# A change to a kernel

A Trainium2 kernel in raw Bass. Each change is traced through the code before it is run; then its result is given, and at the end why.

## The inputs

From the reference program:

~~~python
D_MODEL = 1024
BATCH = 1
SEQ = 128
DEPTH = 2
DEC_BATCH = 1
DEC_SEQ = 256
PAST_LEN = 128
GRID_W = 64
HA = 4
DHA = 64
A_W = HA * 2 * DHA
POOL_WINDOWS = (2, 4, 8, 16)
POOL_G = 4
POOL_GC = 128
POOL_W = POOL_G * POOL_GC
HC = 8
KVC = 2
REPC = HC // KVC
DHC = 64
WINDOW = 128
C_W = HC * DHC
N_BRANCH = 3
BRANCH_W = 512
QBLK = 128
SPLITS = (A_W, A_W, A_W, POOL_W, C_W, KVC * DHC, KVC * DHC)
IN_W = sum(SPLITS)
ROPE_BASE = 10000.0
ROT_HALF = 32
D_FF = 2816
N_EXP = 8
TOP_K = 2
D_FF_E = 1408
N_DENSE = (DEPTH + 1) // 2
N_MOE = DEPTH // 2
EPS = 1e-6
NEG_INF = -1e30
kernel_name = "hybrid_diffusion_prefix_step"
F32 = jnp.float32
_drawn_inputs = setup_inputs
def setup_inputs(seed: int = 0) -> dict:
    key = jax.random.key(seed)
    ks = iter(jax.random.split(key, 40))
    def nrm(shape, scale=1.0):
        return jax.random.normal(next(ks), shape, F32) * scale
    def gain(shape):
        return 1.0 + nrm(shape, 0.05)
    D = D_MODEL
    return {
        "x_prompt": nrm((BATCH, SEQ, D)),
        "x_sample": nrm((DEC_BATCH, DEC_SEQ, D)),
        "cache_diff_k": nrm((DEC_BATCH, DEPTH, PAST_LEN, HA, 2, DHA)),
        "cache_diff_v": nrm((DEC_BATCH, DEPTH, PAST_LEN, HA, 2 * DHA)),
        "cache_win_k": nrm((DEC_BATCH, DEPTH, PAST_LEN, KVC, DHC)),
        "cache_win_v": nrm((DEC_BATCH, DEPTH, PAST_LEN, KVC, DHC)),
        "c": nrm((DEC_BATCH, D)),
        "c_ctx": nrm((D,)),
        "w_ada": nrm((DEPTH, D, 6 * D), 0.5 * D ** -0.5),
        "b_ada": nrm((DEPTH, 6 * D), 0.01),
        "norm1_g": gain((DEPTH, D)),
        "norm2_g": gain((DEPTH, D)),
        "w_in": nrm((DEPTH, D, IN_W), D ** -0.5),
        "w_gate": nrm((DEPTH, D, N_BRANCH * D), D ** -0.5),
        "lam_p": nrm((DEPTH, 4, DHA), 0.1),
        "subln_g": gain((DEPTH, 2 * DHA)),
        "w_pool": nrm((DEPTH, POOL_G, POOL_GC, POOL_GC), POOL_GC ** -0.5),
        "pool_scale": gain((DEPTH, POOL_W)),
        "sink": nrm((DEPTH, HC), 0.5),
        "w_branch": nrm((DEPTH, N_BRANCH, BRANCH_W, D), BRANCH_W ** -0.5),
        "w_out": nrm((DEPTH, D, D), D ** -0.5),
        "w_ff_gate": nrm((N_DENSE, D, D_FF), D ** -0.5),
        "w_ff_up": nrm((N_DENSE, D, D_FF), D ** -0.5),
        "w_ff_down": nrm((N_DENSE, D_FF, D), D_FF ** -0.5),
        "w_router": nrm((N_MOE, D, N_EXP), D ** -0.5),
        "w_ex_gate": nrm((N_MOE, N_EXP, D, D_FF_E), D ** -0.5),
        "w_ex_up": nrm((N_MOE, N_EXP, D, D_FF_E), D ** -0.5),
        "w_ex_down": nrm((N_MOE, N_EXP, D_FF_E, D), D_FF_E ** -0.5),
        "final_g": gain((D,)),
    }
def setup_inputs(seed=0):
    import zlib
    import numpy as np
    out = dict(_drawn_inputs(seed))
    spreads = {}
    factors = {'cache_win_k': 3.122,
     'cache_win_v': 3.073,
     'b_ada': 2.898,
     'subln_g': 4.454,
     'pool_scale': 4.079,
     'sink': 22.681,
     'norm2_g': 2.674}
    for name, (base, spread) in spreads.items():
        noise = np.random.default_rng([zlib.crc32(name.encode()), seed]).standard_normal(out[name].shape)
        drawn = base * np.exp(spread * noise) if base else spread * noise
        out[name] = __import__('jax').numpy.asarray(drawn.astype(out[name].dtype))
    for name, factor in factors.items():
        out[name] = (out[name] * factor).astype(out[name].dtype)
    return out
~~~

## The kernel

This version passes the check below. Parts that the changes do not touch are left out, as marked.

~~~python
import math
from contextlib import ExitStack
import numpy as np
import concourse.bass as bass
from concourse import mybir
F32 = mybir.dt.float32
F32R = mybir.dt.float32r
ALU = mybir.AluOpType
ACT = mybir.ActivationFunctionType
X = mybir.AxisListType.X
P = 128
D = 1024
KD = D // P
DEPTH = 2
BLK = 3
# ... lines 16 to 31 left out
MAX_TASKS = N_EXP + (2 * T - 1) // (P + 1)
# ... lines 33 to 97 left out
    before = (q[:, None] < q[None, :]).astype(np.float32)
# ... lines 99 to 105 left out
SLOT_COLS = 2 * P + BLK
def prefix_step_kernel(nc, a, outs, const):
    y_prompt, y_sample, new_dk, new_dv, new_wk, new_wv = outs
    ctx = ExitStack()
    with ctx:
# ... lines 111 to 119 left out
        def sem(name):
            return ctx.enter_context(nc.semaphore(name))
# ... lines 122 to 142 left out
        ones = place("ones", [P])
# ... lines 144 to 161 left out
        posq = place("posq", [BLK, MAX_TASKS + 2])
# ... lines 163 to 191 left out
        lamprod = at("lamprod", 256, gbuf_at + 3072, shape=[DEPTH * 2, DHA])
        xtok = at("xtok", BLK * D, scratch_at, shape=[BLK, D])
        poolm = at("poolm", POOL_COLS, scratch_at, shape=[4, T + 2 * P])
        hidhi = at("hidhi", KF * T, shared, F32R, [KF, T])
        hidlo = at("hidlo", KF * T, shared + KF * T * 4, F32R, [KF, T])
        sil = at("sil", 2 * T, shared + 2 * KF * T * 4, shape=[2, T])
        val = at("val", 2 * T, shared + 2 * KF * T * 4 + 3072, shape=[2, T])
        mraw = [raw[:, j, :] for j in range(RING)] + [
            at(f"mraw{j}", SLOT, shared + 4 * SLOT * j)[:, :] for j in range(MRAW - RING)]
        rows = at("rows", 3 * D, shared + 4 * SLOT * (MRAW - RING), shape=[3, D])
        h2tok = at("h2tok", BLK * D, hhi_at, shape=[BLK, D])
        xtok2 = at("xtok2", BLK * D, hlo_at, shape=[BLK, D])
        moe_at = hhi_at
        xgh = at("xgh", D, moe_at, F32R, [KD, P])
        xgl = at("xgl", D, moe_at + 4 * D, F32R, [KD, P])
        xrow = at("xrow", D, moe_at + 8 * D)
        ymax = at("ymax", BLK * D, moe_at, shape=[BLK, D])
        ymin = at("ymin", BLK * D, scratch_at, shape=[BLK, D])
        esil = at("esil", 512, oraw_at)
        lrow = at("lrow", T, oraw_at)
        ysq = at("ysq", D, oraw_at + 5632)
        evalu = at("evalu", 512, oraw_at + 2048)
        gat = at("gat", T, oraw_at + 4096, shape=[BLK, P])
        ehh = at("ehh", KF * P, oraw_at + 5632, F32R, [KF, P])
        ehl = at("ehl", KF * P, oraw_at + 5632 + 4 * KF * P, F32R, [KF, P])
        NQ = MAX_TASKS + 2
        owner = at("owner", NQ * N_EXP, gbuf_at + 1536, shape=[NQ, N_EXP])
        by_task = at("by_task", BLK * NQ * N_EXP, gbuf_at + 1536 + 4 * NQ * N_EXP, shape=[BLK, NQ, N_EXP])
        slotc_at = gbuf_at + 1536 + 4 * (BLK + 1) * NQ * N_EXP
        slotc = at("slotc", SLOT_COLS, slotc_at)
        tk_at = slotc_at + (4 * SLOT_COLS + 31) // 32 * 32
        tk = at("tk", 6 * NQ, tk_at, shape=[6, NQ])
        rowx_at = tk_at + (24 * NQ + 31) // 32 * 32
        rowx = at("rowx", 2 * BLK * N_EXP, rowx_at, shape=[2, BLK, N_EXP])
        assert rowx_at + 8 * BLK * N_EXP <= oraw_at
        assert 5632 + 8 * KF * P <= 3 * 4 * 4 * T and 4 * SLOT * (MRAW - RING) + 12 * D <= top[0] - shared
        ssum = at("ssum", 2 * T, olo_at, shape=[2, T])
        rcmp = at("rcmp", 2 * BLK * 64, gbuf_at, shape=[2, BLK, 64])
        rope_t = at("rope_t", 512, oraw_at, shape=[2, 256])
        assert top[0] <= sb_end, (top[0], sb_end)
        assert shared + 2 * KF * T * 4 + 6144 <= sb_end
        ident = cst[:, 0:P]
        mask = cst[:, C_MASK:C_ROPE].rearrange("p (i k) -> p i k", i=2)
        rope = cst[:, C_ROPE:C_TRI].rearrange("p (b c i) -> p b c i", b=2, c=2)
        tri = cst[:, C_TRI:C_POOL]
        ps = ctx.enter_context(nc.psum_tensor("ps", [P, 8, 512], F32))
        def pair(g):
            return ps[:, 2 * g:2 * g + 2, 0:T]
        raw_in = [sem(f"raw_in{j}") for j in range(RING)]
        hi_done, lo_done, mm_done = sem("hi_done"), sem("lo_done"), sem("mm_done")
        ada_row, ada_turned, ada_read = sem("ada_row"), sem("ada_turned"), sem("ada_read")
        early_in = [sem(f"early_in{j}") for j in range(EARLY)]
        x_in, const_in, mods_ready = sem("x_in"), sem("const_in"), sem("mods_ready")
        res_done, half_done, down_m = sem("res_done"), sem("half_done"), sem("down_m")
        rstd_ready, rms_bc = sem("rstd_ready"), sem("rms_bc")
        init_in, ones_set = sem("init_in"), sem("ones_set")
        x_tr, x_ev, v_tr, v_ev = sem("x_tr"), sem("x_ev"), sem("v_tr"), sem("v_ev")
        sil_zeroed, silc_ready, pick_ready = sem("sil_zeroed"), sem("silc_ready"), sem("pick_ready")
        sqs_done, mod_done = sem("sqs_done"), sem("mod_done")
        sq_done, ssq_done, xn_done, hf_done = sem("sq_done"), sem("ssq_done"), sem("xn_done"), sem("hf_done")
        h_ready = sem("h_ready")
        first_high, first_ready = sem("first_high"), sem("first_ready")
        win_evac, rope_done, tr_done, tr_evac = sem("win_evac"), sem("rope_done"), sem("tr_done"), sem("tr_evac")
        proj_block = sem("proj_block")
        layer_in = [sem(f"layer_in{l}") for l in range(DEPTH)]
        poolm_in, kv_out = sem("poolm_in"), sem("kv_out")
        pool_mm, pool_ev, pooly_mm = sem("pool_mm"), sem("pool_ev"), sem("pooly_mm")
        s_done, nmax_done, e_done, p_done = sem("s_done"), sem("nmax_done"), sem("e_done"), sem("p_done")
        tp_done, pt_evac, pv_done, o_evac = sem("tp_done"), sem("pt_evac"), sem("pv_done"), sem("o_evac")
        osq_done, oss_done, on_done = sem("osq_done"), sem("oss_done"), sem("on_done")
        orec_done, ospread_done = sem("orec_done"), sem("ospread_done")
        oh_done, o_ready = sem("oh_done"), sem("o_ready")
        gate_evac, merge_done, merge_read = sem("gate_evac"), sem("merge_done"), sem("merge_read")
        merge_top = sem("merge_top")
        mh_done, merged_ready = sem("mh_done"), sem("merged_ready")
        rt_done, sel_ready = sem("rt_done"), sem("sel_ready")
        mraw_in = [sem(f"mraw_in{j}") for j in range(MRAW)]
        h2_tr, h2_ev, h2_out, slotc_in, pos_mm = sem("h2_tr"), sem("h2_ev"), sem("h2_out"), sem("slotc_in"), sem("pos_mm")
        x2_tr, x2_ev, g2_tr, g2_ready = sem("x2_tr"), sem("x2_ev"), sem("g2_tr"), sem("g2_ready")
# ... lines 271 to 276 stand in the diff
        row_ready, ymin_in = sem("row_ready"), [sem(f"ymin_in{b}") for b in range(BLK)]
        ymax_in = [sem(f"ymax_in{b}") for b in range(BLK)]
        fin_x, fin_sq, fin_std, fin_y = sem("fin_x"), sem("fin_sq"), sem("fin_std"), sem("fin_y")
        sil_done, hid_done, unit_done = sem("sil_done"), sem("hid_done"), sem("unit_done")
        y_out = sem("y_out")
        h2d = nc.dram_tensor("h2d", [T, D], F32).ap()
        g2d = nc.dram_tensor("g2d", [KD, 2 * P], F32).ap()
        yd = nc.dram_tensor("yd", [MAX_TASKS * P, D], F32).ap()
        chain_v, chain_u, chain_m = sem("chain_v"), sem("chain_u"), sem("chain_m")
        rms_done, orms_done = sem("rms_done"), sem("orms_done")
        lam_done, lam_sums, chain_p = sem("lam_done"), sem("lam_sums"), sem("chain_p")
        rt_sub, rt_exp, wrout_in = sem("rt_sub"), sem("rt_exp"), sem("wrout_in")
        pool_step, down_step = sem("pool_step"), sem("down_step")
        n_init = 5 + 3 + 2
        def gate_slot(l, o, half, j):
            return BASE[l] + N_WIN + 6 * o + 3 * half + j + sum(ADA_SLOTS[2 * l + 2:2 * l + 2 + min(o, 2)])
        def branch_slot(l, o, half):
            return gate_slot(l, o, half, 2)
        def out_slot(l, j):
            return gate_slot(l, 3, 0, 0) + j
        def ada_slot(phase, i):
            if phase == 0:
                return i
            if phase == 1:
                return ADA_SLOTS[0] + 3 + RING * i
            l, kind = (phase - 2) // 2, (phase - 2) % 2
            return gate_slot(l, kind + 1, 0, 0) - ADA_SLOTS[phase] + i
        def win_slot(l, s):
            if l or s >= N_WIN:
                return BASE[l] + s
            return ADA_SLOTS[0] + s + (max(s, 1) - 1) // 2
        of_ada = {ada_slot(phase, i) for phase in range(6) for i in range(ADA_SLOTS[phase])}
        def raw_turn(n):
            return n // RING + 1 - sum(m <= n and m % RING == n % RING for m in EARLY_BUF)
        def ada_raw(n):
            return early[:, EARLY_BUF[n], :] if n in EARLY_BUF else raw[:, n % RING, :]
        def last_user(n, unless):
            return max([m for m in range(n % RING, n, RING) if m not in unless], default=-1)
        def early_wait(n):
            return 32 * (1 + sum(m < n and EARLY_BUF[m] == EARLY_BUF[n] for m in EARLY_BUF))
        def ada_turn(phase):
            return phase + GROUPS
        def split_count(n):
            return n - sum(x < n for x in of_ada)
        def evac_turn(l, u, b):
            return WIN_INC * l + 3 * u + b + 1 - (u > KV_C)
        def block_turn(l, u, b):
            return 2 * (len(PROJ) - 1) * l + 2 * (u - (u > KV_C)) + b + 1
        def gate_pair(l, n):
            return (n - gate_slot(l, 0, 0, 0)) % 2
        def proj_out(u):
            return ps[:, 3 * (u % 2):3 * (u % 2) + 3, 0:PROJ[u][1]]
        def turned_banks(ti):
            if ti % 2 == 0:
                return (0, 1) if ti in (0, 4) else (3, 4)
            return (2, 6) if ti in (1, 5) else (5, 6)
        def sum_bank(i):
            return 0 if i == 2 else 4
        def raw_wait(eng, n, more=0):
            if n in EARLY_BUF:
                eng.wait_ge(early_in[EARLY_BUF[n]], early_wait(n))
            else:
                eng.wait_ge(raw_in[n % RING], more + 32 * raw_turn(n))
        block = ctx.enter_context(nc.Block())
        @block.sync
        def _(sp):
            def halves(n, dst, src, axis_cols=None):
                prior = last_user(n, EARLY_BUF)
                if n in EARLY_BUF:
                    prior = max([m for m in EARLY_BUF if m < n and EARLY_BUF[m] == EARLY_BUF[n]], default=-1)
                if prior in of_ada:
                    sp.wait_ge(mm_done, prior + 1)
                elif prior >= 0:
                    sp.wait_ge(lo_done, split_count(prior + 1))
                for i in range(2):
                    sp.dma_start(dst[i], src[i]).then_inc(early_in[EARLY_BUF[n]] if n in EARLY_BUF else
                                                          raw_in[n % RING], 16)
            def k_by_cols(n, w, k, c0, width):
                d = ada_raw(n)[:, 0:k * width].rearrange("p (k c) -> p k c", k=k)
# ... lines 356 to 391 left out
            for l in range(DEPTH):
# ... lines 393 to 406 left out
                if l == 0:
                    n0 = UNITS_AT[l]
                    with sp.Fori(0, N_HALF) as u:
                        w = [x.rearrange("(k p) c -> p k c", p=P) for x in (
                            a["w_ff_gate"][0][:, bass.ds(u * F_U, F_U)], a["w_ff_up"][0][:, bass.ds(u * F_U, F_U)],
                            a["w_ff_down"][0][bass.ds(u * F_U, F_U), :])]
# ... lines 413 to 416 left out
            def expert(e):
                return [a[f"w_ex_{x}"][0, e].rearrange("(k p) c -> p k c", p=P) if isinstance(e, int) else
                        a[f"w_ex_{x}"][0, bass.ds(e, 1)].rearrange("e (k p) c -> p (e k) c", p=P)
# ... lines 420 to 441 left out
            with sp.Fori(0, last) as q:
                w, after = [expert(sp.value_load(tasks[0:1, bass.ds(i, 1)], min_val=0, max_val=N_EXP - 1))
# ... lines 444 to 447 left out
            w = expert(sp.value_load(tasks[0:1, bass.ds(last, 1)], min_val=0, max_val=N_EXP - 1))
# ... lines 449 to 456 left out
        def _(pool):
            pool.memset(epsc[:, :], EPS)
            pool.memset(ones[:, :], 1.0).then_inc(ones_set, 1)
# ... lines 460 to 486 left out
            pool.dma_start(slotc[:, :], const[:, C_SLOT:C_SLOT + SLOT_COLS]).then_inc(slotc_in, 16)
# ... lines 488 to 497 left out
            def gather(n, col):
                pool.indirect_dma_start(xrow[:, :], None, h2d, bass.IndirectOffsetOnAxis(ap=idxi[:, col:col + 1], axis=0)
                                        ).then_inc(xr_in, 16)
            def store(q):
                pool.wait_ge(ya_ev, q + 2)
                pool.wait_ge(yv_ev, q + 2)
                pool.dma_start(yd[bass.ds(q * P, P), :], ysb[:, :]).then_inc(yd_out, 16)
# ... lines 505 to 517 left out
            for b in range(BLK):
                pool.indirect_dma_start(ymin[:, b, :], None, yd, bass.IndirectOffsetOnAxis(ap=rowi[:, 0, b:b + 1], axis=0)
# ... lines 520 to 523 left out
            for b in range(BLK):
                pool.indirect_dma_start(ymax[:, b, :], None, yd, bass.IndirectOffsetOnAxis(ap=rowi[:, 1, b:b + 1], axis=0)
                                        ).then_inc(ymax_in[b], 16)
        @block.tensor
        def _(pe):
# ... lines 529 to 558 left out
            def mean_squares(i):
# ... lines 560 to 562 left out
                for n, part in enumerate(parts):
# ... lines 564 to 568 left out
                    for b in range(BLK):
                        t = slice(b * P, (b + 1) * P)
                        mm = pe.matmul(ps[:, sum_bank(i) + b, 0:1], part[:, t], ones[:, 0:1], start=(n == 0), stop=(left == 1))
# ... lines 572 to 735 left out
            def head_squares(l):
                pe.wait_ge(osq_done, l + 1)
                for h in range(4):
                    g = slice(32 * h, 32 * h + 32)
                    mm = pe.matmul(ps[g, 4, 0:T], ones[:, 0:32], osq[:, h, :], start=True, stop=True,
# ... lines 741 to 781 left out
                    n = branch_slot(l, o, half)
                    pe.wait_ge(lo_done, split_count(n + 1))
                    pe.wait_ge(o_ready, 3 * l + o + 1)
                    if o:
                        pe.wait_ge(ada_read, ada_turn(2 * l + o + 1))
                    if half:
                        pe.wait_ge(merge_done, i)
                    w = slot(n, 4)
                    for q in range(4):
                        if q == 2 and half and o < 2:
                            pe.wait_ge(gate_evac, 12 * l + 4 * (o + 1))
                            scores(l, o, 0)
                            scores(l, o, 1)
                        for k in range(4):
                            mm = mm3(ps[:, 4 + q, 0:T], [y[:, k, q * P:(q + 1) * P] for y in w],
                                     [y[:, k, :] for y in (ohi, olo)], k == 0, k == 3)
                    mm.then_inc(mm_done, 1)
            def out_projection(l):
                pe.wait_ge(merged_ready, 2 * l + 1)
                pe.wait_ge(gate_evac, 12 * (l + 1))
                first = [out_slot(l, j) for j in range(2)]
                for half in range(2):
                    pe.wait_ge(merged_ready, 2 * l + half + 1)
                    for n in first:
                        if half == 0:
                            pe.wait_ge(lo_done, split_count(n + 1))
                        w = slot(n, KD)
                        for j in range(2):
                            for k in range(4 * half, 4 * half + 4):
                                mm = mm3(ps[:, 2 * gate_pair(l, n) + j, 0:T], [y[:, k, j * P:(j + 1) * P] for y in w],
                                         [y[:, k, :] for y in (hhi, hlo)], k == 0, k == KD - 1)
                            if half:
                                mm.then_inc((half_done, mm_done)[j], 1)
                for j in range(2, 4):
                    n = out_slot(l, j)
                    if l == 1 and j == 2:
                        pe.wait_ge(merge_done, 6 * DEPTH)
                        for v in range(2):
                            mm = pe.transpose(ps[0:KD, 7, v * P:(v + 1) * P], mods[:, 1, G2:G2 + KD, v], ident)
                        mm.then_inc(g2_tr, 1)
                    pe.wait_ge(lo_done, split_count(n + 1))
                    pe.wait_ge(res_done, 8 * l + 2 * (j - 1))
                    wide(l, n, slot(n, KD), (hhi, hlo))
            def router():
                pe.wait_ge(wrout_in, 16)
                for k in range(KD):
                    if k % 2 == 0:
                        pe.wait_ge(chain_m, 8 * 3 + k + 2)
                        pe.wait_ge(mod_done, 4 * 3 + k // 2 + 1)
                    g = 32 * (k % 4)
                    mm = pe.matmul(ps[g:g + 32, 7, 0:T], wrout[:, k, :], macc[:, k, :], start=(k < 4), stop=(k >= 4),
                                   tile_position=(0, g))
                mm.then_inc(rt_rows, 1)
                pe.wait_ge(lrow_ready, 1)
                for b in range(BLK):
                    mm = pe.matmul(ps[:, 7, T + b * N_EXP:T + (b + 1) * N_EXP], lrow[:, b * P:(b + 1) * P], pick[:, 0:N_EXP],
                                   start=True, stop=True)
                mm.then_inc(rt_done, 1)
                for b in range(BLK):
                    pe.wait_ge(x2_ev, b + 1)
                    for k in range(KD):
                        mm = pe.transpose(ps[:, 2 * b + k // 4, (k % 4) * P:(k % 4 + 1) * P],
                                          macc[:, k, b * P:(b + 1) * P], ident)
                    mm.then_inc(h2_tr, 1)
                pe.wait_ge(sel_ready, 1)
                pe.wait_ge(slotc_in, 16)
                pe.matmul(ps[:, 6, 0:32], slotc[:, 0:P], selz[:, 24:56], start=True, stop=False)
                for c in range(1, 4):
                    mm = pe.matmul(ps[:, 6, 0:32], ones[:, :], selz[:, 24 - 8 * c:56 - 8 * c], start=False, stop=(c == 3))
                mm.then_inc(pos_mm, 1)
            def first_rows():
                pe.wait_ge(gat_ready, 1)
                pe.wait_ge(h2_ev, BLK)
                for k in range(KD):
                    for b in range(BLK):
                        mm = pe.matmul(ps[:, 2 + k // 4, (k % 4) * P:(k % 4 + 1) * P], h2tok[:, b, k * P:(k + 1) * P],
                                       gat[:, b, :], start=(b == 0), stop=(b == BLK - 1))
                    if k == 3:
                        mm.then_inc(half_rows, 1)
# ... lines 861 to 870 stand in the diff
                    mm = pe.transpose(ps[:, 2 + k // 4, (k % 4) * P:(k % 4 + 1) * P], xrow[:, k * P:(k + 1) * P], ident)
                mm.then_inc(xg_tr, 1)
            def hidden_turned(c, q):
                pe.wait_ge(val_done, q * 3 + (c + 4))
                pe.wait_ge(ehid_done, q * 3 + (c + 2))
                for i in range(CHUNKS[c] // P):
                    mm = pe.transpose(ps[:, 6 + c % 2, i * P:(i + 1) * P], evalu[:, i * P:(i + 1) * P], ident)
                mm.then_inc(ht_done, 1)
            def expert_task(q, more):
                n0 = UNITS_AT[1]
                for s in range(E_GU):
                    c, which, kh = s // 4, s % 4 // 2, s % 2
                    if s < 2:
                        pe.wait_ge(xg_ready, 2 * q + s + 1)
                    pe.wait_ge(lo_done, q * E_UNIT + split_count(n0 + s + 1))
                    if s % 4 == 0 and c != 1:
                        pe.wait_ge(val_done, q * 3 + (3 if c == 0 else 4))
                    w = [x[:, s % RING, 0:E_USED[s]].rearrange("p (k c) -> p k c", k=4) for x in (whi, wlo)]
                    for k in range(4):
                        kk = 4 * kh + k
                        mm = mm3(ps[:, 2 * (c % 2) + which, 0:CHUNKS[c]], [y[:, kk, :] for y in (xgh, xgl)],
                                 [y[:, k, :] for y in w], kk == 0, kk == KD - 1)
                    mm.then_inc(mm_done, 1)
                    if s in (5, 9):
                        hidden_turned(s // 4 - 1, q)
                    if s == 4 and more:
                        slots_of(q + 2)
                for i, f in enumerate(E_DOWN):
                    s = E_GU + i
                    pe.wait_ge(lo_done, q * E_UNIT + split_count(n0 + s + 1))
                    if i == 0:
                        pe.wait_ge(ya_ev, q + 1)
                        pe.wait_ge(yv_ev, q + 1)
                    if i in (0, 2, 4):
                        pe.wait_ge(ehid_done, q * 3 + (i // 2 + 4))
                    w = [x[:, s % RING, 0:E_USED[s]].rearrange("p (k c) -> p k c", c=D) for x in (whi, wlo)]
                    for c, kf in enumerate(f):
                        for m in range(2):
                            mm = mm3(ps[:, 4 + m, :], [y[:, kf, :] for y in (ehh, ehl)],
                                     [y[:, c, m * 512:(m + 1) * 512] for y in w], kf == 0, kf == KF - 1)
                    mm.then_inc(mm_done, 1)
                    if i == 0 and more:
                        rows_turned(q * 16 + 16)
                    if i == 1:
                        hidden_turned(2, q)
            def experts():
                first_rows()
                pe.wait_ge(pos_ready, 1)
                last = pe.value_load(tasks[0:1, NQ:NQ + 1], min_val=N_EXP - 1, max_val=MAX_TASKS - 1)
                with pe.Fori(0, last) as q:
                    expert_task(q, True)
                expert_task(last, False)
            def units():
                n0 = UNITS_AT[0]
                pe.wait_ge(res_done, 8)
                with pe.Fori(0, N_HALF) as u:
                    def column(s, ks):
                        w = [x[:, s % RING, :].rearrange("p (w k c) -> p w k c", w=2, k=KD) for x in (whi, wlo)]
                        for j in range(2):
                            for k in ks:
                                mm = mm3(ps[:, 2 * (s % 2) + j, 0:T], [y[:, j, k, :] for y in w],
                                         [y[:, k, :] for y in (hhi, hlo)], k == 0, k == KD - 1)
                        if KD - 1 in ks:
                            mm.then_inc(mm_done, 1)
                    pe.wait_ge(first_ready, 1)
                    for s in range(2):
                        pe.wait_ge(lo_done, u * UNIT + split_count(n0 + s + 1))
                        pe.wait_ge(unit_done, u * 8 + 2 * (s + 1))
                        column(s, (0,))
                    for p in range(4):
                        pe.wait_ge(h_ready, 4 + p + 1)
                        for s in range(2):
                            column(s, (2 * p, 2 * p + 1) if p else (1,))
                    for s in range(2, GU):
                        pe.wait_ge(lo_done, u * UNIT + split_count(n0 + s + 1))
                        pe.wait_ge(hid_done, u * GU + (s - 1))
                        column(s, range(KD))
                    for i, f in enumerate(DOWN):
                        s = GU + i
# ... lines 950 to 1380 left out
        def _(dve):
            count = [0]
            def link(ins):
                count[0] += 1
                ins.then_inc(chain_v, 1)
                dve.wait_ge(chain_v, count[0])
# ... lines 1387 to 1609 left out
            def router():
# ... lines 1611 to 1614 left out
                mx = small[:, 0, 0:BLK]
                pairs = [P, BLK, 8, 8]
                mine, other = lg.unsqueeze(3).to_broadcast(pairs), lg.unsqueeze(2).to_broadcast(pairs)
                gt, eq = (rcmp[:, i].rearrange("p b (e j) -> p b e j", e=8) for i in range(2))
                first_wins = tri.rearrange("p (e j) -> p e j", e=8).unsqueeze(1).to_broadcast(pairs)
                dve.tensor_tensor(gt, other, mine, ALU.is_gt)
                link(dve.tensor_tensor(eq, other, mine, ALU.is_equal))
                link(dve.tensor_tensor(eq, eq, first_wins, ALU.mult))
                link(dve.tensor_tensor(gt, gt, eq, ALU.add))
                link(dve.tensor_reduce(sel, gt, X, ALU.add))
                dve.tensor_scalar(sel, sel, 1.5, None, ALU.is_lt).then_inc(sel_ready, 1)
                link(dve.tensor_reduce(mx, lg, X, ALU.max))
                dve.tensor_tensor(lg, lg, mx.unsqueeze(2).to_broadcast([P, BLK, 8]), ALU.subtract).then_inc(rt_sub, 1)
                dve.wait_ge(pos_mm, 1)
                pos = ps[:, 6, 0:BLK * 8].rearrange("p (b e) -> p b e", b=BLK)
                link(dve.scalar_tensor_tensor(posx[:, :, :], pos, 1.0, sel, ALU.add, ALU.mult))
                for b in range(BLK):
                    x = dve.tensor_scalar(gat[:, b, :], slotc[:, P:2 * P], 1.0, posx[:, b, 0:1], ALU.add, ALU.is_equal)
                x.then_inc(gat_ready, 1)
                count, first, behind = tk[:, 0, 0:8], tk[:, 1, 0:8], tk[:, 2, 0:8]
                link(dve.tensor_scalar(tk[:, 3, 0:8], ps[:, 6, 24:32], P + 0.5, None, ALU.is_gt))
                link(dve.tensor_scalar(count, ps[:, 6, 24:32], 2 * P + 0.5, None, ALU.is_gt))
                link(dve.scalar_tensor_tensor(count, tk[:, 3, 0:8], 1.0, count, ALU.add, ALU.add))
                square8 = by_task[:, 0, 0:8, :]
                link(dve.tensor_tensor(square8, tri.rearrange("p (e j) -> p e j", e=8),
                                       count.unsqueeze(1).to_broadcast([P, 8, 8]), ALU.mult))
                link(dve.tensor_reduce(first, square8, X, ALU.add))
                link(dve.tensor_tensor(behind, first, count, ALU.add))
                index = slotc[:, P:P + NQ].unsqueeze(2).to_broadcast([P, NQ, 8])
                begun = by_task[:, 0]
                dve.tensor_tensor(begun, first.unsqueeze(1).to_broadcast([P, NQ, 8]), index, ALU.is_gt)
                link(dve.tensor_tensor(owner[:, :, :], behind.unsqueeze(1).to_broadcast([P, NQ, 8]), index, ALU.is_gt))
                link(dve.tensor_tensor(owner[:, :, :], owner[:, :, :], begun, ALU.subtract))
                base = tk[:, 4, :]
                dve.tensor_tensor(by_task[:, 0], owner[:, :, :], slotc[:, P:P + 8].unsqueeze(1).to_broadcast([P, NQ, 8]), ALU.mult)
                link(dve.tensor_tensor(by_task[:, 1], owner[:, :, :], first.unsqueeze(1).to_broadcast([P, NQ, 8]), ALU.mult))
                dve.tensor_reduce(tk[:, 5, :], by_task[:, 0], X, ALU.add)
                link(dve.tensor_reduce(base, by_task[:, 1], X, ALU.add))
                link(dve.tensor_tensor(base, slotc[:, P:P + NQ], base, ALU.subtract))
                link(dve.tensor_scalar(base, base, float(P), 1.0, ALU.mult, ALU.add))
                link(dve.tensor_scalar(tk[:, 3, 0:1], tk[:, 2, 7:8], -1.0, None, ALU.add))
                dve.tensor_copy(tasks[:, 0:NQ], tk[:, 5, :])
                dve.tensor_copy(tasks[:, NQ:NQ + 1], tk[:, 3, 0:1]).then_inc(pos_ready, 1)
                for b in range(BLK):
                    x = dve.tensor_tensor(by_task[:, b], owner[:, :, :], posx[:, b, :].unsqueeze(1).to_broadcast([P, NQ, 8]),
                                          ALU.mult)
                link(x)
                link(dve.tensor_reduce(posq[:, :, :], by_task[:, :, :, :], X, ALU.add))
                link(dve.tensor_tensor(posq[:, :, :], posq[:, :, :], base.unsqueeze(1).to_broadcast([P, BLK, NQ]),
                                       ALU.subtract))
                dve.memset(fin[:, 0, 0:1], 0.0).then_inc(val_done, 3)
                dve.memset(fin[:, 0, 1:2], 0.0).then_inc(ehid_done, 3)
                dve.memset(fin[:, 0, 2:3], 0.0).then_inc(yv_ev, 1)
                for h in range(2):
                    first_low(h)
            def shares():
                ex, mx = rsm[:, :, 8:16], small[:, 0, 0:BLK]
                sel = selz[:, 24:48].rearrange("p (b e) -> p b e", b=BLK)
                dve.wait_ge(rt_exp, 1)
                g8 = gwe[:, :, :]
                link(dve.tensor_tensor(g8, ex, sel, ALU.mult))
                link(dve.tensor_reduce(mx, g8, X, ALU.add))
                link(dve.reciprocal(mx, mx))
                link(dve.tensor_tensor(g8, g8, mx.unsqueeze(2).to_broadcast([P, BLK, 8]), ALU.mult))
            def row_numbers():
                g8, first, row, other = gwe[:, :, :], tk[:, 1, 0:8], rowx[:, 0], rowx[:, 1]
                sel = selz[:, 24:48].rearrange("p (b e) -> p b e", b=BLK)
                link(dve.tensor_scalar(tk[:, 4, 0:8], first, float(P), None, ALU.mult))
                link(dve.tensor_tensor(row, sel, tk[:, 4, 0:8].unsqueeze(1).to_broadcast([P, BLK, 8]), ALU.mult))
                link(dve.tensor_tensor(row, row, posx[:, :, :], ALU.add))
                link(dve.tensor_reduce(rowf[:, 1, :], row, X, ALU.max))
                link(dve.tensor_reduce(rowf[:, 2, :], row, X, ALU.add))
                link(dve.scalar_tensor_tensor(rowf[:, 0, :], rowf[:, 2, :], -1.0, rowf[:, 1, :], ALU.add, ALU.subtract))
            def row_shares():
                g8, row, other = gwe[:, :, :], rowx[:, 0], rowx[:, 1]
                link(dve.tensor_tensor(other, row, rowf[:, 1, :].unsqueeze(2).to_broadcast([P, BLK, 8]), ALU.is_equal))
                link(dve.tensor_tensor(other, other, g8, ALU.mult))
                link(dve.tensor_reduce(wrow[:, 1, :], other, X, ALU.add))
                link(dve.tensor_tensor(other, g8, other, ALU.subtract))
# ... lines 1694 to 1703 stand in the diff
            def gathered_low(n):
                dve.wait_ge(xgh_done, n - 1)
                dve.tensor_tensor(xgl[:, :, :].rearrange("p k c -> p (k c)"), ps[:, 2:4, :].rearrange("p a c -> p (a c)"),
                                  xgh[:, :, :].rearrange("p k c -> p (k c)").bitcast(F32), ALU.subtract).then_inc(xg_ready, 2)
            def first_low(h):
                dve.wait_ge(half_high, h + 1)
                k = slice(4 * h, 4 * h + 4)
                dve.tensor_tensor(xgl[:, k, :].rearrange("p k c -> p (k c)"), ps[:, 2 + h, :],
                                  xgh[:, k, :].rearrange("p k c -> p (k c)").bitcast(F32), ALU.subtract).then_inc(xg_ready, 1)
            def expert_lo(s, q):
                m = s % E_UNIT
                dve.wait_ge(hi_done, q * E_UNIT + split_count(UNITS_AT[1] + s + 1))
                dve.tensor_tensor(wlo[:, m % RING, 0:E_USED[m]], mraw[m % MRAW][:, 0:E_USED[m]],
                                  whi[:, m % RING, 0:E_USED[m]].bitcast(F32), ALU.subtract).then_inc(lo_done, 1)
            def expert_task(q, more):
                n0 = UNITS_AT[1]
                for s in range(E_UNIT):
                    if s in (4, 8, 12):
                        c = s // 4 - 1
                        dve.wait_ge(mm_done, q * E_UNIT + (n0 + s))
                        dve.wait_ge(esil_done, q * 3 + (c + 1))
                        dve.tensor_tensor(evalu[:, 0:CHUNKS[c]], esil[:, 0:CHUNKS[c]], ps[:, 2 * (c % 2) + 1, 0:CHUNKS[c]],
                                          ALU.mult).then_inc(val_done, 1)
                    if more or s + 2 < E_UNIT:
                        expert_lo(s + 2, q)
                    if s in (6, 10, 14):
                        c = (s - 6) // 4
                        dve.wait_ge(ehh_done, q * 3 + (c + 1))
                        k = slice(4 * c, 4 * c + CHUNKS[c] // P)
                        dve.tensor_tensor(ehl[:, k, :].rearrange("p k c -> p (k c)"), ps[:, 6 + c % 2, 0:CHUNKS[c]],
                                          ehh[:, k, :].rearrange("p k c -> p (k c)").bitcast(F32), ALU.subtract
# ... lines 1735 to 1741 stand in the diff
                        shares()
                    if s == 5 and not more:
                        row_numbers()
                    if s == 7 and not more:
                        row_shares()
                    if s == 13 and more:
                        gathered_low(q + 2)
                dve.wait_ge(mm_done, q * E_UNIT + (n0 + E_UNIT))
                dve.wait_ge(yd_out, q * 16 + 32)
                dve.tensor_copy(ysb[:, 512:D], ps[:, 5, :]).then_inc(yv_ev, 1)
            def experts():
                dve.wait_ge(pos_ready, 1)
                last = dve.value_load(tasks[0:1, NQ:NQ + 1], min_val=N_EXP - 1, max_val=MAX_TASKS - 1)
                with dve.Fori(0, last) as q:
                    expert_task(q, True)
                expert_task(last, False)
                def weighed(y, r, b):
                    link(dve.scalar_tensor_tensor(y[:, b, :], y[:, b, :], wrow[:, r, b:b + 1], rows[:, 1 if b == 0 else 0, :],
                                                  ALU.mult, ALU.mult))
                    return dve.tensor_tensor(xtok2[:, b, :], xtok2[:, b, :], y[:, b, :], ALU.add)
                def scaled(b):
                    dve.wait_ge(fin_std, b + 1)
                    link(dve.reciprocal(fin[:, 1, b:b + 1], fin[:, 1, b:b + 1]))
                    dve.scalar_tensor_tensor(xtok2[:, b, :], xtok2[:, b, :], fin[:, 1, b:b + 1], rows[:, 2, :],
                                             ALU.mult, ALU.mult).then_inc(fin_y, 1)
                dve.wait_ge(rows_in, 48)
                for b in range(BLK):
                    dve.wait_ge(ymin_in[b], 16)
                    link(weighed(ymin, 0, b))
                for b in range(BLK):
                    dve.wait_ge(ymax_in[b], 16)
                    weighed(ymax, 1, b).then_inc(fin_x, 1)
                    if b:
                        scaled(b - 1)
                scaled(BLK - 1)
            def units():
                n0 = UNITS_AT[0]
                for u in range(N_HALF):
                    def unit_lo(s):
                        used = len(DOWN[s - GU]) * D if GU <= s < UNIT else SLOT
                        dve.wait_ge(hi_done, u * UNIT + split_count(n0 + s + 1))
                        dve.tensor_tensor(wlo[:, s % RING, 0:used], raw[:, s % RING, 0:used],
                                          whi[:, s % RING, 0:used].bitcast(F32), ALU.subtract).then_inc(lo_done, 1)
                    for s in range(UNIT):
                        if s + 2 <= UNIT:
                            unit_lo(s + 2)
                        if s < GU:
                            dve.wait_ge(sil_done, u * GU + (s + 1))
                            dve.tensor_tensor(val[:, s % 2, :], sil[:, s % 2, :], ps[:, 2 * (s % 2) + 1, 0:T], ALU.mult
                                              ).then_inc(chain_u, 1)
                            dve.wait_ge(chain_u, u * (2 * GU) + (2 * s + 1))
                            dve.tensor_copy(hidhi[:, s, :], val[:, s % 2, :]).then_inc(chain_u, 1)
                            dve.wait_ge(chain_u, u * (2 * GU) + (2 * s + 2))
                            dve.tensor_tensor(hidlo[:, s, :], val[:, s % 2, :], hidhi[:, s, :].bitcast(F32),
                                              ALU.subtract).then_inc(hid_done, 1)
                    for m in range(KD):
                        if m < KD - 1:
                            dve.wait_ge(down_m, u * (KD - 1) + (m + 1))
                        else:
                            dve.wait_ge(mm_done, u * UNIT + (n0 + UNIT))
                        for v, t in ((0, slice(P, T)), (1, slice(0, P))):
                            x = dve.scalar_tensor_tensor(xT[:, m, t], ps[:, m, t], mods[:, 0, G2 + m, v:v + 1], xT[:, m, t],
                                                         ALU.mult, ALU.add)
                        x.then_inc(unit_done, 1)
                        if m == (3 if u < N_HALF - 1 else KD - 1):
                            unit_lo(UNIT + 1)
                        if m == 4:
                            dve.wait_ge(sq_done, u * 5 + (SQ0[1] + 7))
                            dve.tensor_tensor(ssum[:, :, :], macc[:, 0:2, :], macc[:, 2:4, :], ALU.add).then_inc(sqs_done, 1)
            dve.memset(rope_t[:, :, :], 0.0).then_inc(unit_done, 8)
            dve.memset(sil32[:, :, :], 0.0).then_inc(sil_zeroed, 1)
            dve.memset(wrout[:, :, :], 0.0).then_inc(sil_zeroed, 1)
            dve.memset(selz[:, :], 0.0)
            dve.wait_ge(const_in, 16)
            dve.wait_ge(init_in, 16 * n_init)
            dve.tensor_reduce(pick[:, :], ident.rearrange("p (j v) -> p v j", v=32), X, ALU.add).then_inc(pick_ready, 1)
            link(dve.tensor_tensor(lamprod[:, :, :], lamrow[:, :, 0, :], lamrow[:, :, 1, :], ALU.mult))
            link(dve.tensor_reduce(lamp[:, :, :].rearrange("p l i -> p (l i)"), lamprod[:, :, :], X, ALU.add))
            dve.tensor_scalar(nsink[:, :, :], sinkr[:, :, :], -1.0, None, ALU.mult).then_inc(lam_sums, 1)
# ... lines 1821 to 1899 left out
~~~

## The check

Each version is built for the chip and then run in the instruction-level simulator with its race detector on. The run must end, and the outputs must be finite and agree with the reference within bounds. A version can fail by a data race, a semaphore race, a deadlock, NaN or inf, wrong values, a read of memory that it has not written, or a refusal by the build. The simulator fills memory that was never written with NaN and refuses most reads of bytes that still belong to an earlier tile. The race detector takes semaphore waits and drains, with what follows from them, as order. Queue order serves between TensorE's matmuls and transposes, except in the row-tile case below; on another engine it does not order a compute instruction's write after an earlier compute instruction's read, whatever the distance. It also counts as data races, when nothing orders them, two engines on one PSUM bank and 32-partition quadrant, reads included; two matmuls from different row tiles of one tiling mode into one bank and quadrant; and two Pool instructions in which different Q7 cores both read or both write the same 16 partitions, the cores being counted from each operand's start partition. A wait on an engine's compute instruction covers its earlier compute instructions. Most reads of SBUF or PSUM bytes last written under another tensor's name are refused, padding included.

## Change 1, to the kernel above

~~~diff
--- before.py
+++ after.py
@@ -271,6 +271,7 @@
         g2_out, rows_in, rt_rows, lrow_ready = sem("g2_out"), sem("rows_in"), sem("rt_rows"), sem("lrow_ready")
         pos_ready, gat_ready, idx_mm, idx_ready = sem("pos_ready"), sem("gat_ready"), sem("idx_mm"), sem("idx_ready")
         xr_in, xg_tr, xgh_done, xg_ready = sem("xr_in"), sem("xg_tr"), sem("xgh_done"), sem("xg_ready")
+        token_part = sem("token_part")
         half_rows, half_high = sem("half_rows"), sem("half_high")
         esil_done, val_done, ht_done, ehh_done = sem("esil_done"), sem("val_done"), sem("ht_done"), sem("ehh_done")
         ehid_done, ya_ev, yv_ev, yd_out = sem("ehid_done"), sem("ya_ev"), sem("yv_ev"), sem("yd_out")
@@ -861,10 +862,7 @@
                 mm.then_inc(xg_tr, 1)
             def slots_of(n):
                 pe.wait_ge(gat_ready, n)
-                for b in range(BLK):
-                    mm = pe.matmul(ps[:, 7, 0:1], gat[:, b, :], slotc[:, 2 * P + b:2 * P + b + 1], start=(b == 0),
-                                   stop=(b == BLK - 1))
-                mm.then_inc(idx_mm, 1)
+                pe.matmul(ps[:, 7, 0:1], gat[:, 0, :], ones[:, 0:1], start=True, stop=True).then_inc(idx_mm, 1)
             def rows_turned(arrived):
                 pe.wait_ge(xr_in, arrived)
                 for k in range(KD):
@@ -1694,10 +1692,15 @@
                 link(dve.tensor_reduce(wrow[:, 0, :], other, X, ALU.add))
                 link(dve.tensor_scalar(rowf[:, 1, :], rowf[:, 1, :], -1.0, None, ALU.add))
                 dve.tensor_copy(rowi[:, :, :], rowf[:, 0:2, :]).then_inc(row_ready, 1)
-            def slot_matrix(pos):
+            def token_matrix(pos, q):
                 for b in range(BLK):
-                    x = dve.tensor_scalar(gat[:, b, :], slotc[:, P:2 * P], pos(b), None, ALU.is_equal)
-                x.then_inc(gat_ready, 1)
+                    x = dve.tensor_scalar(gat[:, b, :], slotc[:, P:2 * P], pos(b), slotc[:, 2 * P + b:2 * P + b + 1],
+                                          ALU.is_equal, ALU.mult)
+                x.then_inc(token_part, 1)
+                dve.wait_ge(token_part, 2 * q + 1)
+                dve.tensor_tensor(gat[:, 0, :], gat[:, 0, :], gat[:, 1, :], ALU.add).then_inc(token_part, 1)
+                dve.wait_ge(token_part, 2 * q + 2)
+                dve.tensor_tensor(gat[:, 0, :], gat[:, 0, :], gat[:, 2, :], ALU.add).then_inc(gat_ready, 1)
             def token_of(n, col):
                 dve.wait_ge(idx_mm, n - 1)
                 dve.tensor_copy(idxi[:, col:col + 1], ps[:, 7, 0:1]).then_inc(idx_ready, 1)
@@ -1735,7 +1738,7 @@
                                           ).then_inc(ehid_done, 1)
                     if s == 2 and more:
                         dve.wait_ge(xg_tr, q + 1)
-                        slot_matrix(lambda b: posq[:, b, bass.ds(q + 1, 1)])
+                        token_matrix(lambda b: posq[:, b, bass.ds(q + 1, 1)], q)
                     if s == 6 and more:
                         token_of(q + 2, 1)
                     if s == 3 and not more:
~~~

### Trace

**1. The diff, in order.**
- Hunk 1 adds one semaphore, `token_part`.
- Hunk 2 (PE, `slots_of`) replaces three matmuls of `gat[:, b, :]` against `slotc[:, 2 * P + b]` by one of `gat[:, 0, :]` against `ones[:, 0:1]`. It touches PSUM bank 7 column 0 and `idx_mm`.
- Hunk 3 (DVE) turns `slot_matrix` into `token_matrix`. Three `tensor_scalar` instructions get a second pointer scalar, and two `tensor_tensor` adds into `gat[:, 0, :]` follow. It uses `token_part` and `gat_ready`.
- Hunk 4 changes the call at `s == 2`, passing `q`.

**2. Semaphore space.** The printed scalar names come to about 118. `ymin_in` and `ymax_in` add 6 and `layer_in` adds 2. `raw_in`, `early_in` and `mraw_in` follow left-out constants, but they are rings of SBUF slots of several KiB each, so they add a handful. The Trainium skill's overview gives 256 hardware semaphores per core, of which some are reserved, so one more likely fits. No other printed semaphore is called `token_part`.

**3. Arithmetic.** The old value for slot j was the sum over b and p of [slotc[p, P+j] == pos_b[p]] * slotc[p, 2P+b]. The new `tensor_scalar` stores exactly that product per b. The two adds sum over b, and the matmul with ones sums over p. Column 0 of `ps[:, 7]` gets one value per slot j, with j on the output partition, as before. A slot with no token gives 0 both ways. With three blocks of 128 tokens the numbers are presumably 0 to 383 (the constant's construction is left out). Such integers are exact in fp32, and each slot has at most one nonzero term.

Could token numbers suffer as the stationary operand, where only 0 and 1 stood before? `gat` and `ones` are F32, not F32R, and the old matmul already carried the token numbers as its moving operand in the same dtype. `mean_squares` and `head_squares` likewise use plain F32 matmuls with `ones`. No narrower dtype enters.

**4. Unmatched tokens.** Could the product spoil a row where `posq` is a filler? `posx` is 0 for unselected tokens, and `posq` is then 0 - base. For an owned task base = 128 * (task - first) + 1, at least 1, so `posq` is negative and never equals a slot 0..127. If posx is 5 and base is 1, posq is 4, which is slot 4. The comparison is unchanged, and a zero product stays zero.

**5. Operand legality.** The call has input `slotc[:, P:2P]`, pointer scalars `posq[:, b, q+1]` and `slotc[:, 2P+b]`, and ops is_equal and mult. The Trainium skill's VectorE page requires two [P, 1] scalars to share a dtype, and both are F32. The form with two scalars and two ops already stands in the router's `gat` line. All operands start at partition 0, so the two SBUF inputs of the new adds share a quadrant. `slotc` has 2P + 3 columns, so b = 2 reads the last one. The add writes exactly the bytes of its first input, 128 elements at the same address, with no shifted overlap.

**6. DVE chain, by values.**
- q = 0: the third `tensor_scalar` brings `token_part` to 1, and the wait is 1. The first add brings it to 2, and the wait is 2. The second add raises `gat_ready` from 1 (router) to 2.
- q = 3: before it the count is 6. The waits are 7 and 8, and `gat_ready` goes to 5 = q + 2.
- Final Fori trip, q = last - 1: the waits are 2 * last - 1 and 2 * last.
- The tail `expert_task(last, False)` skips the block.

Do the first wait's terms cover b = 0 and 1, which carry no increment? A wait on a compute instruction covers its engine's earlier compute instructions, so they are covered. Only DVE increments this semaphore, one instruction at a time with a wait after each, so no other increment can meet a wait. The form `2 * q + ...` in a wait already stands in PE's `xg_ready` wait.

**7. Rewrite of `gat` on the next trip.** The second add reads `gat[:, 2, :]` with no DVE wait on it, and trip q + 1 rewrites that block. Is the write after the read ordered? Trip q + 1 first does `dve.wait_ge(xg_tr, q + 2)` in its own numbering. PE increments `xg_tr` in `rows_turned` of trip q, after `slots_of(q + 2)`, which waited `gat_ready` for q + 2. That increment comes from the second add itself. The path is add, `gat_ready`, PE, `xg_tr`, DVE, and it also covers the PE read of `gat[:, 0, :]`. The first add's read of block 1 is covered by its own wait. For q = 0 the readers are `first_rows` matmuls, and `xg_tr` reaching 1 follows them.

**8. PE sees the final sum.** `slots_of(q + 2)` runs at `s == 4` and waits `gat_ready >= q + 2`, which only the last add of trip q supplies. No earlier instruction of `token_matrix` now raises it, so a half-summed block 0 is never read.

**9. `ones`.** Who wrote it? Pool's memset of the whole tensor did, signalled by `ones_set`. PE's router already multiplies by `ones[:, :]` earlier in PE's order. It comes from `place`, not from an `at` overlay in the printed lines. The `ones_set` wait itself is in left-out lines, while the earlier PE uses rest on the same order.

**10. `slotc` on DVE.** The columns 2P + b arrive by the same DMA as the rest. PE waits `slotc_in` before `pos_mm`, and DVE waits `pos_mm` in `router`, so the read is ordered. The removed matmuls took no waits with them.

**11. Bank 7.** The matmul has start and stop both set and writes one column on 128 partitions. For q >= 1 the last users before it are the c = 1 transposes of trip q - 1, read by ACT (`ehh_done`) and by DVE at s = 10. DVE waits `ehh_done`, then reads, and later raises `gat_ready`, so PE's write follows both. DVE's `token_of` waits `idx_mm >= q + 1`, and one increment per trip remains. The next transpose into bank 7, at s = 9, waits `val_done >= 3q + 5`, raised at DVE s = 8 after `token_of` at s = 6.

**12. Liveness.** The new DVE waits are met by DVE instructions already issued. DVE's `xg_tr` wait at s = 2 needs PE work before this trip's `slots_of`, so no cycle appears.

**13. Weighing.** No fault was found. The riskiest new access is the read of `gat[:, 2, :]` by the last add against the next trip's rewrite, closed by `dve.wait_ge(xg_tr, q + 1)` through `gat_ready`. What remains is the unseen semaphore total and left-out lines. The forecast is a pass.

Verdict before the run: it passes the check (chance of passing: 93 in 100).

### Result

The version passed the check.

## Why change 1 passed

A near version failed with a data race:

~~~text
RaceCondition: Single-core race (core 0)
READ(gat_131) without proper synchronization with prior op WRITE(gat_131) which is DVE instruction #866, but this READ is only synchronized with DVE instructions through #861.
Prior Instruction I-10441 : DVE TensorScalarPtr out=[dt.float32@gat_131_set:[[384, 128], [1, 128]]] in=[dt.float32@slotc_136_set+128:[[259, 128], [1, 128]], dt.float32@posq_82_set:R[DVE_tmp_10444][[45, 128], [1, 1]], dt.float32@slotc_136_set+256:[[259, 128], [1, 1]]] op0=AluOpType.is_equal reverse0=False op1=AluOpType.mult reverse1=False apply_transpose=False is_tensor_scalar_addr=False is_scalar_tensor_tensor=False is_tensor_tensor_scan=False negate_second_output=False 
[cut]
~~~

From that version to this one:

~~~diff
--- before.py
+++ after.py
@@ -272,4 +272,5 @@
         pos_ready, gat_ready, idx_mm, idx_ready = sem("pos_ready"), sem("gat_ready"), sem("idx_mm"), sem("idx_ready")
         xr_in, xg_tr, xgh_done, xg_ready = sem("xr_in"), sem("xg_tr"), sem("xgh_done"), sem("xg_ready")
+        token_part = sem("token_part")
         half_rows, half_high = sem("half_rows"), sem("half_high")
         esil_done, val_done, ht_done, ehh_done = sem("esil_done"), sem("val_done"), sem("ht_done"), sem("ehh_done")
@@ -1692,10 +1693,12 @@
                 link(dve.tensor_scalar(rowf[:, 1, :], rowf[:, 1, :], -1.0, None, ALU.add))
                 dve.tensor_copy(rowi[:, :, :], rowf[:, 0:2, :]).then_inc(row_ready, 1)
-            def token_matrix(pos):
+            def token_matrix(pos, q):
                 for b in range(BLK):
                     x = dve.tensor_scalar(gat[:, b, :], slotc[:, P:2 * P], pos(b), slotc[:, 2 * P + b:2 * P + b + 1],
                                           ALU.is_equal, ALU.mult)
-                link(x)
-                link(dve.tensor_tensor(gat[:, 0, :], gat[:, 0, :], gat[:, 1, :], ALU.add))
+                x.then_inc(token_part, 1)
+                dve.wait_ge(token_part, 2 * q + 1)
+                dve.tensor_tensor(gat[:, 0, :], gat[:, 0, :], gat[:, 1, :], ALU.add).then_inc(token_part, 1)
+                dve.wait_ge(token_part, 2 * q + 2)
                 dve.tensor_tensor(gat[:, 0, :], gat[:, 0, :], gat[:, 2, :], ALU.add).then_inc(gat_ready, 1)
             def token_of(n, col):
@@ -1736,5 +1739,5 @@
                     if s == 2 and more:
                         dve.wait_ge(xg_tr, q + 1)
-                        token_matrix(lambda b: posq[:, b, bass.ds(q + 1, 1)])
+                        token_matrix(lambda b: posq[:, b, bass.ds(q + 1, 1)], q)
                     if s == 6 and more:
                         token_of(q + 2, 1)
~~~

The easiest break is inside `token_matrix`. The first add reads `gat[:, 0, :]` right after DVE wrote it, and the second add reads that add's output, all in a runtime `Fori`.

The near version ordered these with `link`, which raises a Python counter once while the kernel is traced and waits for that fixed number. `chain_v`, however, grows again on every trip. From the second trip on, the constant is already met, so the wait orders nothing.

The message fits. The write is the `is_equal`/`mult` instruction whose second scalar is `slotc` at +256, which is `2 * P + 0`, so block 0. The read of `gat` is synchronized only through #861, not #866. The reader is cut off; likely it is the first add, and the trip is not named.

The passing version waits for `2 * q + 1` and `2 * q + 2` on `token_part`, which gains two increments per trip, so each wait needs this trip's writes. The deciding rule comes from the code (a fixed count against a semaphore that keeps growing) and the message. The Trainium skill's VectorE page agrees that the DRAIN after a DVE op does not make a same-engine read after write safe, and that a semaphore removes the stale read.

The next trip's rewrite of `gat` is held by `dve.wait_ge(xg_tr, q + 1)`, through `gat_ready` and PE.

On a chip. No chip run of this version is shown, and a pass in the simulator leaves that open.

The trace in hindsight. The forecast was right. Step 6 decided it: it ran `token_part` by trip and found waits of 1 and 2 at q = 0, 7 and 8 at q = 3, and 2 * last - 1 and 2 * last on the final trip, each met only by that trip's instructions. Step 7 closed the rewrite of `gat`. The pass settles for this build the semaphore total of step 2 and, in the simulator, the token numbers of step 3 and the `ones_set` order of step 9, which rested on left-out lines. The trace did not mention that `link` would have failed here.

To carry over. When dependent instructions on one engine are added inside a runtime loop and ordered by waits on a semaphore that keeps growing, check that every wait value that needs this trip's work grows with the loop index by the increments per trip; a helper that counts in Python while tracing protects only the first trip there.
